# A change to a kernel

A Trainium2 kernel in raw Bass. Each change is traced through the code before it is run; then its result is given, and at the end why.

## The inputs

From the reference program:

~~~python
D_MODEL = 1024
BATCH = 1
SEQ = 512
DEPTH = 2
DEC_BATCH = 1
DEC_SEQ = 64
PAST_LEN = 256
CHUNK = 64
Q_BLOCK = 128
N_EVEN = (DEPTH + 1) // 2
N_ODD = DEPTH // 2
DEEP_ALPHA = (2.0 * DEPTH) ** 0.25
DEEP_BETA = (8.0 * DEPTH) ** -0.25
EPS = 1e-6
D_FF = 2816
GDN_H = 4
GDN_DK = 128
GDN_DV = 128
GDN_CONV = 4
GDN_QKV = GDN_H * (2 * GDN_DK + GDN_DV)
MLA_H = 4
MLA_NOPE = 128
MLA_ROPE = 64
MLA_V = 128
MLA_Q_LORA = 256
MLA_KV_LORA = 128
MLA_SCALE = (MLA_NOPE + MLA_ROPE) ** -0.5
ROPE_THETA = 10000.0
OFF_Z = GDN_QKV
OFF_B = OFF_Z + GDN_H * GDN_DV
OFF_A = OFF_B + GDN_H
OFF_QA = OFF_A + GDN_H
OFF_KVA = OFF_QA + MLA_Q_LORA
IN_COLS = OFF_KVA + MLA_KV_LORA + MLA_ROPE
MIX_OUT = GDN_H * GDN_DV + MLA_H * MLA_V
S5_M = 16
S5_G = D_MODEL // S5_M
S5_P = 64
kernel_name = 'hybrid_streaming_gdn_mla_s5'
~~~

The reference program's inputs, by name, type and shape:

~~~text
x_prompt: float32 [1, 512, 1024]
x_sample: float32 [1, 64, 1024]
c_prompt: float32 [1, 1024]
c_sample: float32 [1, 1024]
cache_mla_latent: float32 [1, 1, 256, 128]
cache_mla_krope: float32 [1, 1, 256, 64]
state_gdn: float32 [1, 1, 4, 128, 128]
state_gdn_conv: float32 [1, 1, 3, 1536]
state_s5_re: float32 [1, 1, 64, 64]
state_s5_im: float32 [1, 1, 64, 64]
w_ada: float32 [2, 1024, 9216]
b_ada: float32 [2, 9216]
ln_g: float32 [2, 3, 1024]
ln_b: float32 [2, 3, 1024]
w_ff_in: float32 [2, 2, 1024, 5632]
w_ff_out: float32 [2, 2, 2816, 1024]
w_mix_in: float32 [1, 1024, 2504]
gdn_conv_w: float32 [1, 4, 1536]
gdn_a_log: float32 [1, 4]
gdn_dt_bias: float32 [1, 4]
gdn_norm_w: float32 [1, 128]
mla_q_norm: float32 [1, 256]
mla_w_q_b: float32 [1, 256, 768]
mla_kv_norm: float32 [1, 128]
mla_w_kv_b: float32 [1, 128, 1024]
w_mix_out: float32 [1, 1024, 1024]
s5_lambda_re: float32 [1, 64, 64]
s5_lambda_im: float32 [1, 64, 64]
s5_log_dt: float32 [1, 64]
s5_b_re: float32 [1, 64, 64, 16]
s5_b_im: float32 [1, 64, 64, 16]
s5_c_re: float32 [1, 64, 16, 64]
s5_c_im: float32 [1, 64, 16, 64]
s5_d: float32 [1, 1024]
s5_w_glu: float32 [1, 1024, 1024]
s5_w_out: float32 [1, 1024, 1024]
~~~

## The kernel

This version passes the check below. Parts that the changes do not touch are left out, as marked.

~~~python
from contextlib import ExitStack
import numpy as np
import concourse.bass as bass
from concourse import mybir
F32 = mybir.dt.float32
F32R = mybir.dt.float32r
ALU = mybir.AluOpType
ACT = mybir.ActivationFunctionType
AX = mybir.AxisListType
P = 128
D = 1024
KD = D // P
SEQ, DEC = 512, 64
TOKENS = SEQ + DEC
# ... lines 15 to 31 left out
HEADS = 4
SUB = 8
NC = TOKENS // SUB
# ... lines 35 to 41 left out
MLA_SCALE = float((128 + 64) ** -0.5)
# ... lines 43 to 49 left out
C_RNS = C_ALOG + 1
# ... lines 51 to 67 left out
class Chain:
    def __init__(self, eng, sem):
        self.eng, self.sem, self.n = eng, sem, 0
    def step(self, ins):
        self.n += 1
        ins.then_inc(self.sem, 1)
        self.eng.wait_ge(self.sem, self.n)
def trunk(nc, i, o):
# ... lines 76 to 137 left out
    ps = nc.alloc_psum_tensor("ps", [P, 8, 512], F32)
# ... lines 139 to 192 left out
    def split_hi(act, g):
# ... lines 194 to 196 left out
        act.activation(w_hi[:, g % NS, 0:WIDTH[g]], w_raw[:, g % NS, 0:WIDTH[g]], ACT.Copy).then_inc(s_whi, 1)
    def split_lo(dve, g):
# ... lines 199 to 202 left out
        dve.tensor_tensor(w_lo[:, g % NS, 0:WIDTH[g]], w_raw[:, g % NS, 0:WIDTH[g]],
                          w_hi[:, g % NS, 0:WIDTH[g]].bitcast(F32), ALU.subtract).then_inc(s_wlo, 1)
    def three(pe, out, wh, wl, mh, ml, start, stop):
        m = None
        for n_, (w, mv) in enumerate(((wh, mh), (wh, ml), (wl, mh))):
# ... lines 208 to 212 left out
        for n_, (w, mv) in enumerate(((wh, mh), (wh, ml), (wl, mh))):
# ... lines 214 to 217 left out
    def keep_warm(pe, bank_, count):
        w = w_hi[:, first["mla"] % NS, :]
        for _ in range(count):
            pe.matmul(ps[:, bank_, :], w[:, 0:P], w[:, P:P + 512], start=True, stop=True)
# ... lines 222 to 325 left out
    def ffn_vector(dve, f):
        site = (0, 2, 3, 5)[f]
        stages = s5_parameter_stages_vector(dve) if f == 2 else {}
        for s, (j0, n) in enumerate(SEGS):
            g0, h0 = first[f"in{f}{s}"], FT * f + j0
            for b in range(n):
# ... lines 332 to 338 left out
                dve.tensor_tensor(h_lo[:, b, :], hf[:, b % 2, :], h_hi[:, b, :].bitcast(F32),
                                  ALU.subtract).then_inc(s_hl, 1)
# ... lines 341 to 395 left out
    def ln_scalar(act, name, n):
        g_next = done(name)
        sq, ln_std, _ = ln_tiles(n)
        for a in range(2):
# ... lines 400 to 410 left out
            for k in range(KD):
                act.wait_ge(s_nrm, ln_count(n, a, k))
                act.activation(half(x, k, a), half(x, k, a), ACT.Identity, scale=ln_g[:, n, k:k + 1],
# ... lines 414 to 416 left out
    def u_scalar(act, n, a, between={}):
# ... lines 418 to 421 left out
        for k in range(KD):
# ... lines 423 to 426 left out
            act.activation(u_full(n)[:, k, lo:hi], x[:, k, lo:hi], ACT.Identity, scale=u_scale[:, n, k, 0:1],
                           bias=u_shift[:, n, k, 0:1]).then_inc(s_uf, 1)
            if n != 4:
                wait_modulated(act, n, a, k)
                act.activation(half(u_hi, k, a), half(u_f32, k, a), ACT.Copy).then_inc(s_uhi, 1)
# ... lines 432 to 441 left out
    def u_gpsimd(pool, n):
        for a in range(2):
            for k in range(KD):
                pool.wait_ge(s_uhi, ln_count(nth(n), a, k))
                pool.tensor_tensor(half(u_lo, k, a), half(u_f32, k, a), half(u_hi, k, a).bitcast(F32),
                                   ALU.subtract).then_inc(s_up, 1)
# ... lines 448 to 451 left out
    def ln_vector(dve, name, n):
# ... lines 453 to 461 left out
        for a in range(2):
# ... lines 463 to 467 left out
            for k in range(KD):
                dve.tensor_tensor(half(x, k, a), half(x, k, a), pair(1)[:, a, :], ALU.subtract).then_inc(s_cen, 1)
# ... lines 470 to 559 left out
    def scale_vector(dve, n):
        link = chains["dve"].step
        shift, scale = mod[:, 3 * n, :, :], mod[:, 3 * n + 1, :, :]
# ... lines 563 to 565 left out
        link(with_bias(dve, 3 * n + 1, scale))
        if n == 0:
            dve.tensor_scalar(u_scale[:, 0, :, :], scale, 1.0, None, ALU.add)
# ... lines 569 to 573 left out
        link(dve.tensor_scalar(scale, scale, 1.0, None, ALU.add))
        dve.tensor_tensor(u_scale[:, n, :, :], scale, g, ALU.mult)
        link(dve.tensor_tensor(u_shift[:, n, :, :], scale, b, ALU.mult))
# ... lines 577 to 589 left out
    kd = rd("kd", [P, 5 * HEADS, P])
# ... lines 591 to 605 left out
    ctok = ru2("ctok", [P, 5, P])
    ge = ru2("ge", [P, HEADS, 10])
    KP0 = ru2.at
    names = ("kp", "vp", "dl", "xi", "zi", "ys", "cm")
    BYTES = HEADS * P * 4
    places = (E1 + QT * TOKENS * 4, E1 + QT * TOKENS * 4 + BYTES, RM0, RM0 + BYTES, KV0, A0 + 20480, A0 + 20480 + BYTES)
    sets = [[ru2(n, [P, HEADS, P]) for n in names],
# ... lines 613 to 649 left out
    s_col = sem("frame_columns_ready")
    s_g1 = [sem(f"block_gram_ready_{w}") for w in range(2)]
    s_dx = [sem(f"block_exponents_ready_{w}") for w in range(2)]
    s_de = [sem(f"block_decays_ready_{w}") for w in range(2)]
    s_kv = [sem(f"block_scaled_ready_{w}") for w in range(2)]
    s_cm = [sem(f"level_part_ready_{w}") for w in range(2)]
# ... lines 656 to 658 left out
    s_xz = [sem(f"level_inverse_ready_{w}") for w in range(2)]
    s_uw = [sem(f"block_solution_ready_{w}") for w in range(2)]
# ... lines 661 to 691 left out
    def mix_in_scalar(act):
        def evacuate(r, m_, dst_p0, dst_p1, dst_s):
            src = pair(2 * r + m_)
            act.activation(dst_p0, src[:, 0:1, :], ACT.Copy)
            act.activation(dst_p1, src[:, 1:2, 0:SEQ - HALF], ACT.Copy)
            return act.activation(dst_s, src[:, 1:2, SEQ - HALF:HALF], ACT.Copy)
# ... lines 698 to 715 left out
        for b in range(4):
            split_hi(act, g_in + 8 + b)
            act.wait_ge(s_blk, g_in + 7 + b)
            for m_ in range(2):
                last = act.activation(halves(dest[2 * b + m_]), pair(2 * (b % 2) + m_), ACT.Copy)
            last.then_inc(s_evac, 1)
    def mix_in_vector(dve):
# ... lines 723 to 726 left out
        W = PADW - 3
        for b in range(6):
            split_lo(dve, g_in + b + 2)
            dve.wait_ge(s_evac, g_in + b + 1)
            for m_ in range(2):
# ... lines 732 to 734 left out
                for a in range(CONV):
                    wcol = cols[:, C_CONV + 4 * t + a:C_CONV + 4 * t + a + 1]
                    if a:
                        dve.wait_ge(s_conv, 4 * t + a)
                        ins = dve.scalar_tensor_tensor(out=ctmp[:, m_, 0:W], in0=xp[:, t, a:a + W],
                                                       scalar=wcol, in1=ctmp[:, m_, 0:W],
                                                       op0=ALU.mult, op1=ALU.add)
                    else:
                        ins = dve.tensor_scalar(ctmp[:, m_, 0:W], xp[:, t, 0:W], wcol, None, ALU.mult)
                    ins.then_inc(s_conv, 1)
# ... lines 745 to 749 left out
    def norms_scalar(act):
        act.wait_ge(s_qkv, QT)
        act.wait_ge(s_evac, g_in + 10)
        step = lambda ins, n_: (ins.then_inc(s_ga, 1), act.wait_ge(s_ga, n_))
        gates = (lambda: act.activation(rows[0:4, :], misc[64:68, :], ACT.Sigmoid),
                 lambda: act.activation(t1[0:4, :], misc[96:100, :], ACT.Identity, bias=cols[96:100, C_DT:C_DT + 1]),
                 lambda: act.activation(t2[0:4, :], t1[0:4, :], ACT.Abs),
                 lambda: act.activation(t2[0:4, :], t2[0:4, :], ACT.Exp, scale=-1.0),
                 lambda: act.activation(t2[0:4, :], t2[0:4, :], ACT.Ln, bias=1.0),
                 lambda: act.activation(cols[0:4, C_ALOG:C_ALOG + 1], cols[0:4, C_ALOG:C_ALOG + 1], ACT.Exp))
        act.wait_ge(s_gv, 1)
        for n_ in range(11):
# ... lines 762 to 767 left out
        step(act.activation(rows[32:36, :], gcum[0:4, :], ACT.Copy), 7)
        step(act.activation(t3[0:4, :], gcum[0:4, :], ACT.Exp), 8)
        step(act.activation(rows[96:100, :], t1[0:4, :], ACT.Exp), 9)
        act.wait_ge(s_nss, 11)
        act.activation(halves(rstd[0:10, :]), pair(0)[0:10], ACT.Sqrt, bias=cols[0:10, C_RNB:C_RNB + 1],
                       scale=cols[0:10, C_RNS:C_RNS + 1]).then_inc(s_nst, 1)
    def norms_vector(dve):
        dve.wait_ge(s_qkv, QT)
        dve.wait_ge(s_out, 32)
        dve.memset(ckv[:, KEYS:KPAD], 0.0)
        dve.memset(rm[0:4, :], 1.0)
        dve.memset(rows[:, :], 0.0).then_inc(s_gv, 1)
        dve.wait_ge(s_gv, 1)
        dve.memset(rm[0:4, :].rearrange("p (c t) -> p c t", t=CH)[:, :, 0:1], 0.0).then_inc(s_gv, 1)
        dve.wait_ge(s_ga, 6)
        dve.scalar_tensor_tensor(out=t1[0:4, :], in0=t1[0:4, :], scalar=0.0, in1=t2[0:4, :], op0=ALU.max,
                                 op1=ALU.add).then_inc(s_gv, 1)
        dve.wait_ge(s_gv, 3)
        dve.tensor_scalar(t1[0:4, :], t1[0:4, :], cols[0:4, C_ALOG:C_ALOG + 1], -1.0, ALU.mult,
                          ALU.mult).then_inc(s_dve, 1)
        chains["dve"].n += 1
        dve.wait_ge(s_dve, chains["dve"].n)
        dve.tensor_tensor_scan(gcum[0:4, :], rm[0:4, :], t1[0:4, :], 0.0, ALU.mult, ALU.add).then_inc(s_gv, 1)
        dve.wait_ge(s_gv, 4)
        g3 = gcum[0:4, :].rearrange("p (c t) -> p c t", t=CH)
        dve.tensor_tensor(t1[0:4, :].rearrange("p (c t) -> p c t", t=CH),
                          g3[:, :, CH - 1:CH].broadcast_to([4, 9, CH]), g3, ALU.subtract).then_inc(s_gv, 1)
        dve.wait_ge(s_ga, 9)
        dve.tensor_tensor(rows[64:68, :], rows[0:4, :], t3[0:4, :], ALU.mult).then_inc(s_gv, 1)
        dve.wait_ge(s_nst, 1)
        dve.reciprocal(rn[0:10, :], rstd[0:10, :]).then_inc(s_rn, 1)
        for j in range(10):
            dve.wait_ge(s_rb, j + 1)
            spread = pair(1 + j % 3)
            if j < 8:
                ins = dve.tensor_tensor(halves(qkv[:, j, :]), halves(qkv[:, j, :]), spread, ALU.mult)
            elif j == 8:
                for m_ in range(2):
                    ins = dve.scalar_tensor_tensor(out=halves(qa[:, m_, :]), in0=halves(qa[:, m_, :]),
                                                   scalar=cols[:, C_QN + m_:C_QN + m_ + 1], in1=spread,
                                                   op0=ALU.mult, op1=ALU.mult)
            else:
                ins = dve.scalar_tensor_tensor(out=halves(ckv[:, 0:TOKENS]), in0=halves(kvraw[:, :]),
                                               scalar=cols[:, C_KVN:C_KVN + 1], in1=spread,
                                               op0=ALU.mult, op1=ALU.mult)
            ins.then_inc(s_ru, 1)
        dve.wait_ge(s_ct, 1)
        dve.tensor_copy(ctok[:, 0:4, :], ps[:, 0, :].rearrange("p (b c) -> p b c", b=4))
        dve.tensor_copy(ctok[0:64, 4, :], ps[0:64, 1, 0:P]).then_inc(s_col, 1)
        dve.wait_ge(s_ru, 10)
        dve.wait_ge(s_col, 1)
    def norms_tensor(pe):
        pe.wait_ge(s_evac, g_in + 10)
        for n_ in range(11):
            pe.wait_ge(s_nsq, n_ + 1)
            j = NORM_ROW[n_]
            for a in range(2):
                m = pe.matmul(pair(0)[0:16, a, :], onecol[:, 15 - j:31 - j], halves(sqm[:, n_ % 2, :])[:, a, :],
                              start=n_ == 0, stop=n_ == 10)
            m.then_inc(s_nss, 1)
        pe.wait_ge(s_wlo, g_mla + 1)
        keep_warm(pe, 7, 22)
        pe.wait_ge(s_rn, 1)
        for j in range(10):
            if j >= 3:
                pe.wait_ge(s_ru, j - 2)
            for a in range(2):
                m = pe.matmul(pair(1 + j % 3)[:, a, :], ident[0:10, j:j + 1].broadcast_to([10, P]),
                              halves(rn[0:10, :])[:, a, :], start=True, stop=True)
            m.then_inc(s_rb, 1)
        pe.wait_ge(s_gv, 6)
        pe.wait_ge(s_ru, 10)
        for b, t0, n_ in BLK:
            m = pe.transpose(ps[0:n_, b // 4, (b % 4) * P:(b % 4) * P + P], rows[:, t0:t0 + n_], ident[:, :])
        m.then_inc(s_ct, 1)
    def bank(n_, rows_=P, width=P):
        return ps[0:rows_, n_, 0:HEADS * P].rearrange("p (h c) -> p h c", h=HEADS)[:, :, 0:width]
    PAIRS_OF_BLOCKS = [BLK[0:2], BLK[2:4], BLK[4:5]]
    LEVELS = 6
    def level_banks(w):
        return (5, 6, 7) if w == 0 else (0, 1, 2)
    def scan_beside(j, lv):
        return 4 * (j - 1) + lv - 1 if j and lv <= 4 else None
    def block_of_chunk_done(eng, c):
        b = c // 2
        eng.wait_ge(s_bd[b % 2], b // 2 + 1)
    def gdn_tensor(pe):
# ... lines 855 to 862 stand in the diff
            q, k, v = (lambda h, i_=i_: qkv[:, 4 * i_ + h, t0:t0 + n_] for i_ in range(3))
            for h in range(HEADS):
                m = pe.matmul(bank(0, P, n_)[:, h, :], ident[0:4, h:h + 1].broadcast_to([4, P]),
                              gcum[0:4, t0:t0 + n_], start=True, stop=True)
            m.then_inc(s_g1[w], 1)
# ... lines 868 to 881 stand in the diff
            pe.wait_ge(s_cm[w], LEVELS * j + lv + 1)
            if lv:
                pe.wait_ge(s_xz[w], LEVELS * j + lv)
            for h in range(HEADS):
                m = pe.matmul(bank(level_banks(w)[0], n_, n_)[:, h, :], cm[0:n_, h, 0:n_],
                              zi[0:n_, h, 0:n_] if lv else ident[0:n_, 0:n_], start=True, stop=True)
            m.then_inc(s_y[w], 1)
        def updates(b, n_, lv):
            w, j = b % 2, b // 2
            xi, ys = sets[w][3], sets[w][5]
            pe.wait_ge(s_ys[w], (LEVELS - 1) * j + lv)
            for h in range(HEADS):
                m = pe.matmul(bank(level_banks(w)[1], n_, n_)[:, h, :], xi[0:n_, h, 0:n_], ys[0:n_, h, 0:n_],
                              start=True, stop=True)
            if lv < LEVELS - 1:
                for h in range(HEADS):
                    m = pe.matmul(bank(level_banks(w)[2], n_, n_)[:, h, :], ys[0:n_, h, 0:n_],
                                  xi[0:n_, h, 0:n_], start=True, stop=True)
            m.then_inc(s_zx[w], 1)
        def solution(b, n_, paired):
            w, j = b % 2, b // 2
            kp, vp, zi = sets[w][0], sets[w][1], sets[w][4]
            if j:
                pe.wait_ge(s_st, 4 * j + 1)
                pe.wait_ge(s_oc, 4 * j)
            pe.wait_ge(s_xz[w], LEVELS * (j + 1))
            pe.wait_ge(s_kv[w], j + 1)
            if w:
                pe.wait_ge(s_bd[0], j + 1)
            elif paired:
                pe.wait_ge(s_kv[1], j + 1)
            for h in range(HEADS):
                m = pe.matmul(bank(3, n_)[:, h, :], zi[0:n_, h, 0:n_], vp[0:n_, h, :], start=True, stop=True)
            for h in range(HEADS):
                m = pe.matmul(bank(4, P, n_)[:, h, :], kp[0:n_, h, :], zi[0:n_, h, 0:n_], start=True, stop=True)
            m.then_inc(s_uw[w], 1)
        pe.wait_ge(s_col, 1)
        for j, blocks in enumerate(PAIRS_OF_BLOCKS):
            for b, t0, n_ in blocks:
                gram(b, t0, n_)
                first_product(b, n_, 0)
            for lv in range(1, LEVELS):
                c = scan_beside(j, lv)
                for b, t0, n_ in blocks:
                    first_product(b, n_, lv)
                if c is not None:
                    if lv == 1:
                        pe.wait_ge(s_kv[blocks[-1][0] % 2], j + 1)
                    chunk_state(pe, c)
                for b, t0, n_ in blocks:
                    updates(b, n_, lv)
                if c is not None:
                    chunk_output(pe, c)
                if len(blocks) == 1:
                    keep_warm(pe, 1, 3)
# ... lines 937 to 959 stand in the diff
                if scan_beside(j_, lv) is not None:
                    chunk_copy(act, scan_beside(j_, lv))
            for b, t0, n_ in blocks:
                w, j = b % 2, b // 2
                act.wait_ge(s_uw[w], j + 1)
                act.activation(uv[0:n_, 4 * b:4 * b + 4, :], bank(3, n_), ACT.Copy)
                act.activation(wt[:, 4 * b:4 * b + 4, 0:n_], bank(4, P, n_), ACT.Copy).then_inc(s_bd[w], 1)
    def gdn_vector(dve):
        link = chains["dve"].step
# ... lines 969 to 1001 stand in the diff
            if lv:
                dve.wait_ge(s_y[w], LEVELS * j + lv)
            dve.tensor_tensor(cm[0:n_, :, 0:n_], dl[0:n_, :, 0:n_], mask(lv, n_), ALU.mult).then_inc(s_cm[w], 1)
        def start(b, n_):
            w, j = b % 2, b // 2
# ... lines 1007 to 1017 stand in the diff
        def update(b, n_, lv):
            w, j = b % 2, b // 2
            xi, zi = sets[w][3], sets[w][4]
            _, zb, xb = level_banks(w)
            dve.wait_ge(s_zx[w], (LEVELS - 1) * j + lv)
            if lv < LEVELS - 1:
                dve.tensor_tensor(xi[0:n_, :, 0:n_], xi[0:n_, :, 0:n_], bank(xb, n_, n_), ALU.subtract)
            dve.tensor_tensor(zi[0:n_, :, 0:n_], zi[0:n_, :, 0:n_], bank(zb, n_, n_),
                              ALU.subtract).then_inc(s_xz[w], 1)
            dve.wait_ge(s_xz[w], LEVELS * j + lv + 1)
        dve.wait_ge(s_blk, g_mla)
        dve.memset(st[:, 0, :, :], 0.0).then_inc(s_st, 1)
        for j, blocks in enumerate(PAIRS_OF_BLOCKS):
            for b, t0, n_ in blocks:
                scaled(b, t0, n_)
# ... lines 1033 to 1038 stand in the diff
                    chunk_update(dve, c)
                for b, t0, n_ in blocks:
                    update(b, n_, lv)
                    if lv + 1 < LEVELS:
                        part(b, n_, lv + 1)
                if c is not None:
                    chunk_next_state(dve, c)
    def chunk(c):
        b = c // 2
        r0 = (c % 2) * CH
        return b, r0, 1 if c == 8 else 0
    def chunk_state(pe, c):
        b, r0, s = chunk(c)
        tok = slice(c * CH, c * CH + CH)
        block_of_chunk_done(pe, c)
        pe.wait_ge(s_st, c + 1)
        if c == 8:
            pe.wait_ge(s_s0, 16)
        for h in range(HEADS):
            m = pe.matmul(ps[r0:r0 + CH, 3, h * P:h * P + P], wt[:, 4 * b + h, r0:r0 + CH], st[:, s, h, :],
                          start=True, stop=True)
        m.then_inc(s_sw, 1)
        if c >= 1:
            pe.wait_ge(s_oc, c)
        for h in range(HEADS):
            pe.matmul(chunk_out(h), st_old(c)[:, h, :], qg[:, h, tok], start=h == 0, stop=False)
    def chunk_out(h):
        return ps[:, 4, h * CH:h * CH + CH]
    def chunk_output(pe, c):
        b, r0, s = chunk(c)
        pe.wait_ge(s_su, c + 1)
        for h in range(HEADS):
            m = pe.matmul(bank(3)[:, h, :], kd[r0:r0 + CH, 4 * b + h, :], uu[r0:r0 + CH, c % 2, h, :],
                          start=True, stop=True)
        m.then_inc(s_ku, 1)
        for h in range(HEADS):
            m = pe.matmul(chunk_out(h), uu[r0:r0 + CH, c % 2, h, :], pt[r0:r0 + CH, 4 * b + h, r0:r0 + CH],
                          start=False, stop=h == HEADS - 1)
        m.then_inc(s_so, 1)
    def chunk_update(dve, c):
        b, r0, s = chunk(c)
        block_of_chunk_done(dve, c)
        dve.wait_ge(s_sw, c + 1)
        if c >= 2:
            dve.wait_ge(s_so, c - 1)
        rows_ = slice(r0, r0 + CH)
        dve.tensor_tensor(uu[rows_, c % 2, :, :], uv[rows_, 4 * b:4 * b + 4, :],
                          ps[rows_, 3, :].rearrange("p (h c) -> p h c", h=HEADS), ALU.subtract).then_inc(s_su, 1)
    def chunk_next_state(dve, c):
        s = chunk(c)[2]
        dve.wait_ge(s_ku, c + 1)
        if c:
            dve.wait_ge(s_st, c + 1)
        for h in range(HEADS):
            ins = dve.scalar_tensor_tensor(out=st[:, s, h, :], in0=st[:, s, h, :], scalar=ge[:, h, c:c + 1],
                                           in1=bank(3)[:, h, :], op0=ALU.mult, op1=ALU.add)
        ins.then_inc(s_st, 1)
    def chunk_copy(act, c):
        act.wait_ge(s_so, c + 1)
        act.activation(og[:, :, c * CH:c * CH + CH],
                       ps[:, 4, 0:HEADS * CH].rearrange("p (h t) -> p h t", h=HEADS), ACT.Copy).then_inc(s_oc, 1)
    def scan_tensor(pe):
        keep_warm(pe, 1, 3)
        chunk_state(pe, 8)
        keep_warm(pe, 1, 3)
        chunk_output(pe, 8)
        keep_warm(pe, 1, 6)
    def scan_vector(dve):
        chunk_update(dve, 8)
        dve.wait_ge(s_s0, 16)
        chunk_next_state(dve, 8)
        dve.wait_ge(s_st, 10)
    def st_old(c):
        return st[:, chunk(c)[2], :, :]
    def scan_scalar(act):
        act.activation(zg[:, :, :], zg[:, :, :], ACT.Silu).then_inc(s_zs, 1)
        chunk_copy(act, 8)
    def onorm_scalar(act):
        act.wait_ge(s_oc, 9)
        for h in range(HEADS):
# ... lines 1119 to 1122 left out
        act.activation(halves(rows[0:4, :]), pair(0)[0:4], ACT.Sqrt, bias=cols[0:4, C_OEPS:C_OEPS + 1],
                       scale=1.0 / P).then_inc(s_nst, 1)
        for h in range(HEADS):
# ... lines 1126 to 1128 left out
            act.activation(u_hi[:, h, :], og[:, h, :], ACT.Copy).then_inc(s_oh, 1)
    def onorm_tensor(pe):
# ... lines 1131 to 1137 left out
        keep_warm(pe, 7, 20)
# ... lines 1139 to 1146 left out
    def onorm_vector(dve):
# ... lines 1148 to 1154 left out
        def low(h):
            dve.wait_ge(s_ru, 10 + h + 1)
            dve.wait_ge(s_oh, h + 1)
            dve.tensor_tensor(u_lo[:, h, :], og[:, h, :], u_hi[:, h, :].bitcast(F32), ALU.subtract).then_inc(s_ol, 1)
# ... lines 1159 to 1191 left out
    def mla_tensor(pe):
        keep_warm(pe, 0, 20)
# ... lines 1194 to 1218 left out
        for n_, (w, src) in enumerate(((swap[:, 0, :], qr[:, 0, :]), (swap[:, 0, :], qr[:, 1, :]),
                                       (swap[0:64, 1, :], misc[0:64, :]), (swap[0:64, 2, :], misc[0:64, :]))):
# ... lines 1221 to 1224 left out
        keep_warm(pe, 0, 14)
        pe.wait_ge(s_kr, 3)
        for n in range(NU + 2):
# ... lines 1228 to 1236 left out
            if n < 10:
                keep_warm(pe, 6, 3)
# ... lines 1239 to 1260 left out
    def mla_scalar(act):
# ... lines 1262 to 1264 left out
        for m_ in range(2):
            act.activation(cq_hi[:, m_, :], qa[:, m_, :], ACT.Copy).then_inc(s_ch, 1)
        act.activation(ck_hi[:, :], ckv[:, :], ACT.Copy).then_inc(s_ch, 1)
        for m_ in range(6):
            act.wait_ge(s_mp if m_ < 5 else s_blk, m_ + 1 if m_ < 5 else g_mla + 1)
            dst = qn[:, m_, :] if m_ < 4 else qr[:, m_ - 4, :]
            act.activation(halves(dst), pair(m_ % 4), ACT.Copy).then_inc(s_me if m_ < 5 else s_evac, 1)
        split_hi(act, g_mla + 2)
        for h in range(HEADS):
            act.wait_ge(s_mp, 6 + h)
            act.activation(kn[:, h, :].rearrange("p (a t) -> p a t", a=2), ps[:, 2 * h:2 * h + 2, 0:KPAD // 2],
                           ACT.Copy).then_inc(s_me, 1)
        act.wait_ge(s_ol, 4)
        for t in range(7):
            act.wait_ge(s_mp if t < 6 else s_blk, 10 + t if t < 6 else g_mla + 2)
            act.activation(vt[:, t, :], ps[:, t, :], ACT.Copy).then_inc(s_me if t < 6 else s_evac, 1)
        split_hi(act, g_mla + 3)
        for n in range(NU + 2):
            if n < NU:
# ... lines 1284 to 1287 left out
                act.activation(pp[0:nq, n % 2, 0:nk], ps[0:nq, n % 2, 0:nk], ACT.Exp, bias=sm[0:nq, 1, n:n + 1],
                               scale=MLA_SCALE, accum_out=sm[0:nq, 2, n:n + 1]).then_inc(s_sx, 1)
            if 1 <= n <= NU:
# ... lines 1291 to 1297 left out
                ins = act.activation(ppt[:, u % 2, 0:full, 0:nq], src[:, 0:full, 0:nq], ACT.Copy)
                if nk % P:
                    ins = act.activation(ppt[0:nk % P, u % 2, full, 0:nq], src[0:nk % P, full, 0:nq], ACT.Copy)
                ins.then_inc(s_pc, 1)
            if n >= 2 and n % 4 == 1:
# ... lines 1303 to 1305 left out
                act.activation(u_hi[:, 4:8, q0:q0 + nq],
                               ps[:, 4 + gi % 2, 0:HEADS * nq].rearrange("p (h t) -> p h t", h=HEADS),
                               ACT.Copy).then_inc(s_oh, 1)
    def mla_vector(dve):
        link = chains["dve"].step
        for m_ in range(2):
            dve.wait_ge(s_ch, m_ + 1)
            dve.tensor_tensor(cq_lo[:, m_, :], qa[:, m_, :], cq_hi[:, m_, :].bitcast(F32),
                              ALU.subtract).then_inc(s_cl, 1)
        dve.wait_ge(s_ch, 3)
        dve.tensor_tensor(ck_lo[:, :], ckv[:, :], ck_hi[:, :].bitcast(F32), ALU.subtract).then_inc(s_cl, 1)
# ... lines 1317 to 1329 left out
        for n in range(NU + 2):
# ... lines 1331 to 1345 left out
            if n >= 2 and n % 4 == 1:
# ... lines 1347 to 1349 left out
                dve.tensor_tensor(u_lo[:, 4:8, q0:q0 + nq],
                                  ps[:, 4 + gi % 2, 0:HEADS * nq].rearrange("p (h t) -> p h t", h=HEADS),
                                  u_hi[:, 4:8, q0:q0 + nq].bitcast(F32), ALU.subtract).then_inc(s_ol, 1)
# ... lines 1353 to 1432 left out
    lag_rows = nc.dram_tensor("lag_rows", [KD, P, LAG0 + P], F32, kind="Internal").ap()
    end_matrices = nc.dram_tensor("end_matrices", [KD, P, 2, 4, P], F32, kind="Internal").ap()
    output_matrices = nc.dram_tensor("output_matrices", [KD, P, 2, 4, SUB + 1, 16], F32, kind="Internal").ap()
# ... lines 1436 to 1498 left out
    def turns(eng, link, a, r):
        link(eng.tensor_scalar(r, a, float(1 / (2 * np.pi)), BIG, ALU.mult, ALU.add))
        link(eng.tensor_scalar(r, r, BIG, None, ALU.subtract))
    def without_turns(eng, link, a, r):
        link(eng.scalar_tensor_tensor(out=a, in0=r, scalar=-C1, in1=a, op0=ALU.mult, op1=ALU.add))
        link(eng.scalar_tensor_tensor(out=a, in0=r, scalar=-C2, in1=a, op0=ALU.mult, op1=ALU.add))
        link(eng.tensor_scalar(a, a, -CLIP, CLIP, ALU.max, ALU.min))
    def one(v):
# ... lines 1507 to 1534 left out
    def s5_parameter_stages_vector(dve):
        link = chains["s5"].step
        lr, li = par[:, 0, :], par[:, 1, :]
        theta = par[:, 2, :]
        dt, lrdt, th, k1, cr, ci, den, t0, radius = (sc[:, n, :] for n in range(9))
        tt = lambda out, a, b, op: dve.tensor_tensor(out, a, b, op)
        W = SUB + 1
        p3 = lambda t, w: t[:, 0:PAIRS * w].rearrange("p (q j) -> p q j", j=w)
        def one_frame():
# ... lines 1544 to 1549 left out
            turns(dve, link, th, t0)
            without_turns(dve, link, th, t0)
            link(tt(p3(ang, W), one(th).broadcast_to([P, PAIRS, W]), power_row(0, W), ALU.mult))
            link(tt(pw[:, 0, :, :], one(lrdt).broadcast_to([P, PAIRS, W]), power_row(0, W), ALU.mult))
# ... lines 1554 to 1562 left out
        def input_matrix():
# ... lines 1564 to 1568 left out
            link(dve.tensor_scalar(t0, ar, -1.0, None, ALU.add))
            link(tt(cr, t0, lr, ALU.mult))
# ... lines 1571 to 1574 left out
            link(tt(k1, t0, li, ALU.mult))
            link(tt(ci, ci, k1, ALU.subtract))
            link(tt(ci, ci, den, ALU.mult))
            crb, cib = (one(v).broadcast_to([P, PAIRS, 16]) for v in (cr, ci))
# ... lines 1579 to 1583 left out
            tt(bb[:, 0, :, :], bb[:, 0, :, :], tq, ALU.subtract)
            link(tt(bb[:, 1, :, :], bb[:, 1, :, :], tr, ALU.add))
        def last_states():
# ... lines 1587 to 1590 left out
            link(tt(t0, ai, h_re, ALU.mult))
            tt(ah[:, 0, :], ah[:, 0, :], k1, ALU.subtract)
            link(tt(ah[:, 1, :], ah[:, 1, :], t0, ALU.add))
# ... lines 1594 to 1612 left out
        def end_matrix(n):
            if n:
                dve.wait_ge(s_bs, 16 * n)
            outer(n, SUB, bb, ALU.subtract, ALU.add,
                  [be_new[:, z, :, :].rearrange("p q (j c) -> p q j c", c=16) for z in range(2)], s_be)
        def output_matrix(n):
            if n:
                dve.wait_ge(s_ws, 16 * n)
            outer(n, SUB + 1, c_par, ALU.add, ALU.subtract, [wm_new[:, z, :, :, :] for z in range(2)], s_w5)
        def turning_angles():
            dve.memset(bp[:, :, :, :], 0.0).then_inc(s_pv5, 1)
            link(tt(rot[:, 1, :, :], one(theta).broadcast_to([P, PAIRS, NC]), power_row(17, NC), ALU.mult))
# ... lines 1625 to 1629 left out
        def decay():
            link(dve.tensor_copy(rho[:, :, :], one(radius).broadcast_to([P, PAIRS, NC])))
# ... lines 1632 to 1640 left out
    def s5_parameter_stages_scalar(act):
        step = lambda ins, n_: (ins.then_inc(s_pa, 1), act.wait_ge(s_pa, n_))
        def time_step():
            act.wait_ge(s_ada_t, 4 * ADA_UNITS)
            act.wait_ge(s_par, 16 * 5)
            step(act.activation(sc[:, 0, :], par[:, 2, :], ACT.Exp), 1)
        def powers():
# ... lines 1648 to 1650 left out
            act.activation(pw[:, 0, :, :], pw[:, 0, :, :], ACT.Exp)
            step(act.activation(pw[:, 1, :, :], a3, ACT.Sin), 2)
            step(act.activation(r3, a3, ACT.Abs), 3)
            step(act.activation(r3, r3, ACT.Sin, scale=-1.0, bias=cols[:, C_HPI:C_HPI + 1]), 4)
        def input_pairs():
            act.wait_ge(s_pv5, 2)
            for z in range(2):
                for h in range(2):
                    rows_ = slice(64 * h, 64 * h + 64)
                    act.activation(bp[rows_, z, :, 16 * h:16 * h + 16], bb[rows_, z, :, :], ACT.Copy).then_inc(s_bp, 1)
        def frame():
# ... lines 1662 to 1664 left out
            step(act.activation(rot[:, 0, :, :], rot[:, 0, :, :], ACT.Sin, scale=-1.0,
                                bias=cols[:, C_HPI:C_HPI + 1]), 6)
        return {"out20": {1: time_step, 2: powers}, "out21": {1: input_pairs, 5: frame}}
    def s5_vector(dve):
        link = chains["s5"].step
        tt = lambda out, a, b, op: dve.tensor_tensor(out, a, b, op)
        def states(n):
# ... lines 1672 to 1681 left out
            link(tt(bz[:, 1, :, :], bz[:, 1, :, :], tb[:, :, :], ALU.subtract))
            link(tt(bz[:, :, :, NCP], bz[:, :, :, NCP], ah[:, :, q], ALU.add))
            for z in range(2):
                ins = dve.tensor_tensor_scan(zz[:, z, :, :].rearrange("p q c -> p (q c)"),
                                             rho[:, q, :].rearrange("p q c -> p (q c)"),
                                             bz[:, z, :, :].rearrange("p q c -> p (q c)"), 0.0, ALU.mult, ALU.add)
            link(ins)
# ... lines 1689 to 1695 left out
            tt(x_re, x_re, ta[:, :, :], ALU.subtract)
# ... lines 1697 to 1701 left out
        def low(k):
            dve.wait_ge(s_yh, k + 1)
            tt(u_lo[:, k, :], uf[:, k, :], u_hi[:, k, :].bitcast(F32), ALU.subtract).then_inc(s_yl, 1)
# ... lines 1705 to 1712 left out
        for b in range(4):
            for m_ in range(2):
# ... lines 1715 to 1721 left out
                tt(h_lo[:, k, :], hf[:, m_, :], glu_hi(k).bitcast(F32), ALU.subtract).then_inc(s_gl, 1)
# ... lines 1723 to 1729 left out
    def s5_end_matrix_copy(act, n):
# ... lines 1731 to 1733 left out
        act.activation(eb[:, n % 2, :, :, :].rearrange("p z q c -> p z (q c)"), ps[:, 2:4, :],
                       ACT.Copy).then_inc(s_eb, 1)
    def s5_lag_copy(act, n):
        if n:
            act.wait_ge(s_hs, 16 * n)
        act.activation(hst[:, LAG0:LAG0 + P], ps[:, 0, 4 * NC:4 * NC + P], ACT.Copy).then_inc(s_hc, 1)
    def s5_frames_copy(act, n):
# ... lines 1741 to 1743 left out
        for a in range(2):
            ins = act.activation(u3[0:NC, n % 2, :, 64 * a:64 * a + 64].rearrange("p g (s m) -> p g s m", m=16),
                                 ps[0:NC, a, :].rearrange("p (s g m) -> p g s m", s=4, g=8), ACT.Copy)
        ins.then_inc(s_u3, 1)
    def s5_regrouped_copy(act, n):
# ... lines 1749 to 1752 left out
        act.activation(u2[:, n % 2, :, :].rearrange("p (a g) c -> p a (g c)", a=2), ps[:, 0:2, 0:4 * NC],
                       ACT.Copy).then_inc(s_u2, 1)
# ... lines 1755 to 1761 left out
    def s5_scalar(act):
# ... lines 1763 to 1767 left out
        def high(k):
            act.wait_ge(s_yg, k + 1)
            act.activation(u_hi[:, k, :], uf[:, k, :], ACT.Copy).then_inc(s_yh, 1)
        def output_copy(u):
# ... lines 1772 to 1774 left out
            for a in range(2):
                ins = act.activation(
                    y3[0:NC, u % 2, :, :].rearrange("p t (q a m) -> p t q a m", a=2, m=16)[:, :, :, a, :],
                    ps[0:NC, 4 + a, :].rearrange("p (q t m) -> p t q m", q=4, t=SUB), ACT.Copy)
            ins.then_inc(s_y3, 1)
# ... lines 1780 to 1800 left out
        for b in range(4):
            act.wait_ge(s_blk, g0 + b + 1)
            for m_ in range(2):
                if b >= 1:
                    act.wait_ge(s_gl, 2 * b + m_ - 1)
                ins = act.activation(halves(sg[:, m_, :]), pair(2 * (b % 2) + m_), ACT.Sigmoid)
                ins.then_inc(s_gs, 1)
# ... lines 1808 to 2066 left out
def kernel(**inputs):
# ... lines 2068 to 2094 left out
    aps = {k: nc.dram_tensor(f"in_{k}", v.shape, mybir.dt.from_np(v.dtype), kind="ExternalInput").ap()
           for k, v in a.items()}
    outs = {k: nc.dram_tensor(f"out_{k}", s, F32, kind="ExternalOutput").ap() for k, s in OUTS.items()}
# ... lines 2098 to 2101 left out
~~~

## The check

Each version is built for the chip and then run in the instruction-level simulator with its race detector on. The run must end, and the outputs must be finite and agree with the reference within bounds. A version can fail by a data race, a semaphore race, a deadlock, NaN or inf, wrong values, a read of memory that it has not written, or a refusal by the build. The simulator fills memory that was never written with NaN and refuses most reads of bytes that still belong to an earlier tile.

## Change 1, to the kernel above

~~~diff
--- before.py
+++ after.py
@@ -855,8 +855,8 @@
         def gram(b, t0, n_):
             w, j = b % 2, b // 2
             if w:
-                pe.wait_ge(s_kv[0], j + 1)
-                pe.wait_ge(s_xz[0], LEVELS * j + 1)
+                pe.wait_ge(s_de[0], 3 * j + 2)
+                pe.wait_ge(s_cm[0], LEVELS * j + 1)
             elif j:
                 pe.wait_ge(s_bd[0], j)
                 pe.wait_ge(s_bd[1], j)
@@ -868,14 +868,18 @@
             for h in range(HEADS):
                 m = pe.matmul(bank(1, n_, n_)[:, h, :], k(h), k(h), start=True, stop=True)
             m.then_inc(s_g1[w], 1)
+            if w:
+                pe.wait_ge(s_xz[0], LEVELS * j + 1)
             for h in range(HEADS):
                 m = pe.matmul(bank(2, n_, n_)[:, h, :], k(h), q(h), start=True, stop=True)
             m.then_inc(s_g1[w], 1)
+            if w:
+                pe.wait_ge(s_kv[0], j + 1)
             for i_, f in ((3, k), (4, v)):
                 for h in range(HEADS):
                     m = pe.transpose(bank(i_, n_)[:, h, :], f(h), ident[:, :])
                 m.then_inc(s_g1[w], 1)
-            keep_warm(pe, 7, 18)
+            keep_warm(pe, 7, 6)
         def first_product(b, n_, lv):
             w, j = b % 2, b // 2
             zi, cm = sets[w][4], sets[w][6]
@@ -937,23 +941,40 @@
             for b, t0, n_ in blocks:
                 solution(b, n_, len(blocks) == 2)
     def gdn_scalar(act):
+        def keyed(b, n_):
+            w, j = b % 2, b // 2
+            kp, vp = sets[w][0:2]
+            col = lambda kind, h: ctok[0:n_, b, 32 * kind + h:32 * kind + h + 1]
+            if j:
+                act.wait_ge(s_uw[w], j)
+            act.wait_ge(s_g1[w], 5 * j + 4)
+            for h in range(HEADS):
+                act.activation(kp[0:n_, h, :], bank(3, n_)[:, h, :], ACT.Copy, scale=col(2, h))
+            for h in range(HEADS):
+                act.activation(kd[0:n_, 4 * b + h, :], bank(3, n_)[:, h, :], ACT.Copy, scale=col(3, h))
+            act.wait_ge(s_g1[w], 5 * j + 5)
+            for h in range(HEADS):
+                ins = act.activation(vp[0:n_, h, :], bank(4, n_)[:, h, :], ACT.Copy, scale=col(0, h))
+            ins.then_inc(s_kv[w], 1)
+        act.wait_ge(s_col, 1)
         for j_, blocks in enumerate(PAIRS_OF_BLOCKS):
             for b, t0, n_ in blocks:
                 w, j = b % 2, b // 2
                 dl, ys = sets[w][2], sets[w][5]
-                act.wait_ge(s_g1[w], 5 * j + 1)
+                act.wait_ge(s_dx[w], 3 * j + 1)
+                act.activation(dl[0:n_, :, 0:n_], dl[0:n_, :, 0:n_], ACT.Exp, scale=-1.0).then_inc(s_de[w], 1)
+                act.wait_ge(s_dx[w], 3 * j + 2)
                 if j:
                     act.wait_ge(s_zx[w], (LEVELS - 1) * j)
                 act.activation(ys[:, :, 0:n_], bank(0, P, n_), ACT.Exp).then_inc(s_de[w], 1)
-                act.wait_ge(s_dx[w], 2 * j + 1)
-                act.activation(dl[0:n_, :, 0:n_], dl[0:n_, :, 0:n_], ACT.Exp, scale=-1.0)
                 act.activation(pt[0:n_, 4 * b:4 * b + 4, 0:n_], pt[0:n_, 4 * b:4 * b + 4, 0:n_],
                                ACT.Exp).then_inc(s_de[w], 1)
+                keyed(b, n_)
             for lv in range(1, LEVELS):
                 for b, t0, n_ in blocks:
                     w, j = b % 2, b // 2
                     if lv == 1:
-                        act.wait_ge(s_dx[w], 2 * j + 2)
+                        act.wait_ge(s_dx[w], 3 * j + 3)
                     act.wait_ge(s_y[w], LEVELS * j + lv + 1)
                     act.activation(sets[w][5][0:n_, :, 0:n_], bank(level_banks(w)[0], n_, n_),
                                    ACT.Copy).then_inc(s_ys[w], 1)
@@ -969,33 +990,33 @@
         mask = lambda m_, n_: masks[0:n_, m_:m_ + 1, 0:n_].broadcast_to([n_, HEADS, n_])
         def scaled(b, t0, n_):
             w, j = b % 2, b // 2
-            kp, vp, dl, xi, zi, ys, cm = sets[w]
+            dl = sets[w][2]
             col = lambda kind, h: ctok[0:n_, b, 32 * kind + h:32 * kind + h + 1]
             if j:
                 dve.wait_ge(s_uw[w], j)
             dve.wait_ge(s_g1[w], 5 * j + 1)
-            dve.wait_ge(s_de[w], 2 * j + 1)
             for h in range(HEADS):
-                dve.tensor_scalar(dl[0:n_, h, 0:n_], bank(0, n_, n_)[:, h, :], col(1, h), 0.0, ALU.subtract, ALU.max)
+                ins = dve.tensor_scalar(dl[0:n_, h, 0:n_], bank(0, n_, n_)[:, h, :], col(1, h), 0.0, ALU.subtract,
+                                        ALU.max)
+            ins.then_inc(s_dx[w], 1)
             for h in range(HEADS):
                 ins = dve.tensor_scalar(pt[0:n_, 4 * b + h, 0:n_], bank(0, n_, n_)[:, h, :], col(1, h), 0.0,
                                         ALU.subtract, ALU.min)
             ins.then_inc(s_dx[w], 1)
+            dve.wait_ge(s_g1[w], 5 * j + 2)
+            dve.wait_ge(s_de[w], 3 * j + 1)
+            for h in range(HEADS):
+                ins = dve.scalar_tensor_tensor(out=dl[0:n_, h, 0:n_], in0=bank(1, n_, n_)[:, h, :], scalar=col(0, h),
+                                               in1=dl[0:n_, h, 0:n_], op0=ALU.mult, op1=ALU.mult)
+            link(ins)
+        def decayed(b, t0, n_):
+            w, j = b % 2, b // 2
+            ys = sets[w][5]
+            dve.wait_ge(s_de[w], 3 * j + 2)
             dve.tensor_copy(ge[:, :, 2 * b:2 * b + n_ // CH],
                             ys[:, :, 0:n_].rearrange("p h (c t) -> p h c t", t=CH)[:, :, :, CH - 1])
             dve.tensor_tensor(qg[:, :, t0:t0 + n_], qkv[:, 0:4, t0:t0 + n_], ys[:, :, 0:n_],
                               ALU.mult).then_inc(s_dx[w], 1)
-            dve.wait_ge(s_g1[w], 5 * j + 5)
-            for h in range(HEADS):
-                dve.tensor_scalar(kp[0:n_, h, :], bank(3, n_)[:, h, :], col(2, h), None, ALU.mult)
-                dve.tensor_scalar(kd[0:n_, 4 * b + h, :], bank(3, n_)[:, h, :], col(3, h), None, ALU.mult)
-                ins = dve.tensor_scalar(vp[0:n_, h, :], bank(4, n_)[:, h, :], col(0, h), None, ALU.mult)
-            ins.then_inc(s_kv[w], 1)
-            dve.wait_ge(s_de[w], 2 * j + 2)
-            for h in range(HEADS):
-                ins = dve.scalar_tensor_tensor(out=dl[0:n_, h, 0:n_], in0=bank(1, n_, n_)[:, h, :], scalar=col(0, h),
-                                               in1=dl[0:n_, h, 0:n_], op0=ALU.mult, op1=ALU.mult)
-            link(ins)
         def part(b, n_, lv):
             w, j = b % 2, b // 2
             dl, cm = sets[w][2], sets[w][6]
@@ -1007,11 +1028,13 @@
             xi, zi, cm = sets[w][3], sets[w][4], sets[w][6]
             pts = pt[0:n_, 4 * b:4 * b + 4, 0:n_]
             one = ident[0:n_, 0:n_].rearrange("p (a c) -> p a c", a=1).broadcast_to([n_, HEADS, n_])
+            dve.wait_ge(s_cm[w], LEVELS * j + 1)
+            dve.tensor_tensor(xi[0:n_, :, 0:n_], one, cm[0:n_, :, 0:n_], ALU.subtract)
+            dve.wait_ge(s_g1[w], 5 * j + 3)
+            dve.wait_ge(s_de[w], 3 * j + 3)
             link(dve.tensor_tensor(pts, bank(2, n_, n_), pts, ALU.mult))
-            link(dve.tensor_tensor(pts, pts, mask(6, n_), ALU.mult))
-            dve.wait_ge(s_cm[w], LEVELS * j + 1)
+            dve.tensor_tensor(pts, pts, mask(6, n_), ALU.mult)
             dve.wait_ge(s_y[w], LEVELS * j + 1)
-            dve.tensor_tensor(xi[0:n_, :, 0:n_], one, cm[0:n_, :, 0:n_], ALU.subtract)
             dve.tensor_tensor(zi[0:n_, :, 0:n_], one, bank(level_banks(w)[0], n_, n_),
                               ALU.subtract).then_inc(s_xz[w], 1)
             dve.wait_ge(s_xz[w], LEVELS * j + 1)
@@ -1033,6 +1056,7 @@
                 part(b, n_, 0)
                 start(b, n_)
                 part(b, n_, 1)
+                decayed(b, t0, n_)
             for lv in range(1, LEVELS):
                 c = scan_beside(j, lv)
                 if c is not None:
~~~

### Trace

1. The hunks, in order.
- gram, entry: for w = 1 the waits s_kv[0] and s_xz[0] become s_de[0] ≥ 3j+2 and s_cm[0] ≥ 6j+1. These guard banks 0 and 1.
- gram, middle: s_xz[0] ≥ 6j+1 now stands before bank 2, and s_kv[0] ≥ j+1 before banks 3 and 4. keep_warm on bank 7 goes from 18 to 6.
- gdn_scalar: new `keyed` writes kp, kd and vp from banks 3 and 4 on ScalarE and increments s_kv. s_de now has three counts per block (dl, ys, pt), and the s_dx waits are renumbered.
- gdn_vector: `scaled` gives dl its own s_dx count and forms the dl product earlier. ge and qg move to `decayed`, and the kp/kd/vp writes leave VectorE.
- start: the xi write moves up, and waits on s_g1 (5j+3) and s_de (3j+3) are added.
- main loop: `decayed` is called after part(b, n_, 1).

2. Semaphore counts. Per block, s_dx counts dl as 3j+1, pt as 3j+2 and qg as 3j+3. s_de counts dl exp as 3j+1, ys exp as 3j+2 and pt exp as 3j+3. s_g1 stays at five: bank 0, 1, 2, 3, 4. For j = 0, 1, 2 the ScalarE waits 3j+1, 3j+2, 3j+3 and the VectorE waits 3j+1, 3j+2, 3j+3 all name the intended increment. Each semaphore has one incrementing engine. The numbering agrees throughout.

3. Does block 0 of the first pair run without a cycle?
- PE gram(0) has no entry wait and issues all five groups.
- VectorE writes dl and pt (s_dx[0] = 2). ScalarE does dl exp (s_de[0] = 1), ys, pt (3), then keyed(0) after s_g1[0] = 5, giving s_kv[0] = 1.
- VectorE forms the dl product after s_de[0] ≥ 1, links it, and part 0 gives s_cm[0] = 1. PE first_product(0) gives s_y[0] = 1 and start(0) gives s_xz[0] = 1.
- PE gram(1) waits for s_de[0] ≥ 2, s_cm[0] ≥ 1, s_xz[0] ≥ 1 and s_kv[0] ≥ 1 in turn. None of these needs gram(1).
- decayed(0) needs s_de[0] ≥ 2, and ScalarE has passed that.

At j = 1 the same order holds, with keyed's s_uw[w] ≥ 1 already met by solution. At j = 2 only block 4 runs, with w = 0. No cycle appears.

4. Is bank 0 free when gram(1) overwrites it? Its readers for block 0 are the VectorE dl and pt writes and ScalarE's ys exp. ScalarE waits s_dx[0] ≥ 3j+2 before ys, so s_de[0] ≥ 3j+2 covers all three. Bank 1 has one reader, the linked dl product ahead of s_cm[0] = 6j+1. Bank 2's reader is `link(dve.tensor_tensor(pts, bank(2, n_, n_), pts, ALU.mult))`, which precedes s_xz[0] = 6j+1. Banks 3 and 4 are read by keyed(0) before s_kv[0]. gram is covered bank by bank.

5. The level products of w = 1 also use these banks: `return (5, 6, 7) if w == 0 else (0, 1, 2)`. So first_product(1, n_, 0) writes bank 0, which holds block 1's gcum broadcast. Which waits free it?
- PE side: `pe.wait_ge(s_cm[w], LEVELS * j + lv + 1)`, that is s_cm[1] ≥ 1 for j = 0. With lv = 0 the s_xz wait is skipped.
- s_cm[1] = 1 comes from part(1, n_, 0), directly after scaled(1).
- scaled(1) waits s_g1[1] ≥ 2 and `dve.wait_ge(s_de[w], 3 * j + 1)`, which is only block 1's dl exp.
- ScalarE's next bank 0 access is `act.activation(ys[:, :, 0:n_], bank(0, P, n_), ACT.Exp).then_inc(s_de[w], 1)`. It comes after the dl exp and signals s_de[1] = 2.

Removed wait: the old dl product stood behind s_de[w] ≥ 2j+2, a count given after the ys exp, so s_cm[1] then implied the ys read was over. In the new code the first VectorE wait for s_de[1] ≥ 3j+2 is in `decayed` or later (start's 3j+3). Both come after s_cm[1] has been incremented.

6. Does anything else order block 1's ys exp before first_product(1, n_, 0)? PE's waits before it in gram(1) are s_de[0], s_cm[0], s_xz[0] and s_kv[0], all of block 0. ScalarE runs keyed(0) before block 1's exps, so s_kv[0] says nothing about the later ys exp. s_cm[1] reaches PE through dl exp → dl product → part 0, a chain that leaves ScalarE one instruction before ys. No path remains. PE writes bank 0, partitions 0 to 127, 4×128 fp32 columns, while ScalarE may still be reading all of it. The Trainium skill's PSUM page says two engines on one bank and quadrant at once raise a collision, with no arbitration by the hardware. Block 3 (j = 1) repeats it with s_cm[1] ≥ 7 against s_de[1] = 5. Blocks 0, 2 and 4 write bank 5 and are clear of it.

7. How likely is an overlap in time? After the dl exp VectorE still has four 128-column products, a linked wait and a 512-element multiply, while ScalarE has one 512-element exp whose s_dx count is normally already met. In a usual schedule the exp finishes first, so values would probably be right. That is timing and not a semaphore edge, and a detector that asks for an ordering has none here.

8. The VectorE reads of bank 0 by block 1 (dl and pt) precede the linked product on the same strict FIFO queue, and s_cm[1] follows them. Only the ScalarE read is exposed.

9. Remaining places.
- keyed's operands: ScalarE may read PSUM and take a [P, 1] scale; ctok is covered by `act.wait_ge(s_col, 1)`. Whether kp and vp overlap another buffer rests on left-out lines.
- ys is overwritten by level 1 copies only after s_dx[w] ≥ 3j+3, which follows the ge and qg reads.
- xi no longer follows a link, but it precedes s_xz on VectorE, and its cm input is covered by the s_cm wait.
- chunk_state's use of banks 3 and 4 waits on s_kv of the last block, and ScalarE issues s_kv[0] before s_kv[1].
- keep_warm is only shortened.

10. Weighing: counts, deadlock and arithmetic hold up. The one fault is the lost edge from the ys exp of odd blocks to the first level product in bank 0, present from block 1. The forecast is a data race in PSUM bank 0 between ScalarE's read and TensorE's write, reported before any wrong value would show.

Verdict before the run: it fails with a data race (chance of passing: 13 in 100).

### Result

The version failed with a data race.

~~~text
PsumBankConflict: PSUM bank conflict (core 0): PE WRITE(ps) and the earlier Activation READ(ps) both use PSUM bank 0, partitions 0-31, and nothing orders them: the earlier instruction is Activation instruction #272 and engine PE is only synchronized with Activation instructions through #271.
Prior Instruction I-1531 : ACT Activation wait:S[block_exponents_ready_1]>=2 out=[dt.float32@ys2_121_set:[[512, 128], [1, 512]]] in=[dt.float32@ps_set:[[4096, 128], [1, 512]], 0, 1, 0] func=ActivationFunctionType.Exp  update:S[block_decays_ready_1]++1
Current Instruction I-11530 :  PE Matmult wait:S[level_part_ready_1]>=1 out=[dt.float32@ps_set:[[4096, 128], [1, 128]]] in=[dt.float32@ident_57_set:[[128, 128], [1, 128]], dt.float32@cm2_122_set:[[512, 128], [1, 128]]] start_tensor_calc=True stop_tensor_calc=True tile_size=(128, 128) tile_position=(0, 0) 
~~~

## Trying a fix

Steps 5 and 6 found this: ScalarE #272, block 1's `ys` exp, reads bank 0 and makes block_decays_ready_1 two, while `first_product`'s TensorE write waits only for level_part_ready_1 >= 1, which reaches ScalarE through #271. It needs `s_de[1] >= 3 * j + 2`.

~~~diff
--- before.py
+++ after.py
@@ -887,4 +887,6 @@
             if lv:
                 pe.wait_ge(s_xz[w], LEVELS * j + lv)
+            elif w:
+                pe.wait_ge(s_de[w], 3 * j + 2)
             for h in range(HEADS):
                 m = pe.matmul(bank(level_banks(w)[0], n_, n_)[:, h, :], cm[0:n_, h, 0:n_],
~~~

Count 3j+2 is given by the `ys` exp itself, so the first bank 0 product of blocks 1 and 3 now follows that read. The exp needs only `s_dx[1]` at 3j+2 and an earlier pair's `s_zx[1]`, neither of which needs this product, so no cycle arises. The later `pt` increment comes from the same engine in order. The remaining risk is a second fault in the moved writes or in buffers placed by left-out lines. Chance of passing: 87 in 100.

The patched version passed the check.

The run confirms that the wait closes the order from the `ys` exp to the first product in bank 0; the patched version was not run on a chip. It cures the fault and gives up the overlap of those two instructions. The forecast's "needs only" is false: in ScalarE's queue the exp also stands behind `keyed(0)` or `keyed(2)`, with their waits on `s_g1[0]` and, in `keyed(2)`, on `s_uw[0]`. None of them needs this product.

## Why change 1 failed

The deciding rule is that two engines' uses of one PSUM bank and quadrant must be ordered; it stands in the message and in the Trainium skill's PSUM page. Before the change, the `dl` product waited for `s_de[w], 2 * j + 2`, given after the `ys` exp, so `s_cm` implied that the read was over. That page says overlap on a chip raises `PSUM_COLLISION` and spoils reads. Whether the two would overlap on a chip is not run.

The trace in hindsight. The trace's forecast was right. Step 5 decided it by asking what the s_cm[1] increment still implies once the old s_de wait is gone, and step 6 found no other path. One slip, in step 5: "is in `decayed` or later (start's 3j+3)". The main loop calls `start` before `decayed`, so the first such VectorE wait is start's 3j+3; both still follow the s_cm increment, so the finding stands. Step 7's timing estimate is not run. Step 9 left the kp and vp overlap to left-out lines; the patched version shows no fault there in the simulator.

To carry over. When a change lets a step wait for an earlier count of a semaphore, list every access that the old count also covered, and check that each later conflicting access is still ordered after it, by a wait of its own, through others, or by an explicit drain. In PSUM any access by another engine to the same bank and quadrant conflicts, a read as well as a write.
